# A change to a kernel

A Trainium2 kernel in raw Bass. Each change is traced through the code before it is run; then its result is given, and at the end why.

## The inputs

From the reference program:

~~~python
D_MODEL = 1024
BATCH = 1
SEQ = 512
DEPTH = 2
N_MEM = 256
N_MIXERS = 2
N_A = (DEPTH + 1) // 2
N_B = DEPTH // 2
MIX_WIDTH = D_MODEL
MEM_HEADS = 4
MEM_HEAD_DIM = MIX_WIDTH // 4 // MEM_HEADS
MEM_WIDTH = MEM_HEADS * MEM_HEAD_DIM
MIXER_WIDTH = MIX_WIDTH - MEM_WIDTH
GLA_HEADS = 4
GLA_DV = MIXER_WIDTH // GLA_HEADS
GLA_DK = GLA_DV // 2
GLA_HK = GLA_HEADS * GLA_DK
GLA_GATE_RANK = 16
GLA_GATE_TAU = 16.0
GLA_CHUNK = 64
GLA_IN = 2 * GLA_HK + MIXER_WIDTH + GLA_GATE_RANK + MEM_WIDTH + MIX_WIDTH
DIL_GROUPS = ((128, 1), (512, 4), (2048, 16))
DIL_HEADS = 6
DIL_HEAD_DIM = MIXER_WIDTH // DIL_HEADS
DIL_IN = len(DIL_GROUPS) * 3 * MIXER_WIDTH + MEM_WIDTH + MIX_WIDTH
ROPE_THETA = 500000.0
ROPE_DIM = DIL_HEAD_DIM // 4
NORM_EPS = 1e-6
CTX_LEN = 256
GRID_W = 64
HG_WIDTH = D_MODEL // 2
HG_DIM = 128
HG_HEADS = HG_WIDTH // HG_DIM
CHUNK = 64
DA_WIDTH = D_MODEL // 4
DA_HEADS = 4
DA_V = DA_WIDTH // DA_HEADS
DA_QK = DA_V // 2
Q_BLOCK = 128
FT_GROUPS = 4
def setup_inputs(seed=0):
    out = dict(first_inputs(seed))
    for name, value in second_inputs(seed + 1).items():
        if name != "x":
            out[name + "_2"] = value
    return out
def setup_inputs(seed=0):
    import zlib
    import numpy as np
    out = dict(_drawn_inputs(seed))
    spreads = {}
    factors = {'mem_norm_w': 8.0,
     'norm_w': 2.813,
     'b_gate': 2.694,
     'gla_norm_w': 5.505,
     'norm_g_2': 3.02,
     'hg_lb_logits_2': 8.0,
     'hg_onorm_2': 8.0,
     'da_subln_2': 8.0}
    for name, (base, spread) in spreads.items():
        noise = np.random.default_rng([zlib.crc32(name.encode()), seed]).standard_normal(out[name].shape)
        drawn = base * np.exp(spread * noise) if base else spread * noise
        out[name] = __import__('jax').numpy.asarray(drawn.astype(out[name].dtype))
    for name, factor in factors.items():
        out[name] = (out[name] * factor).astype(out[name].dtype)
    return out
~~~

## The kernel

This version passes the check below. Parts that the changes do not touch are left out, as marked.

~~~python
import math
import itertools
from collections import Counter
from contextlib import ExitStack
import numpy as np
import concourse.bass as bass
from concourse import mybir
F32 = mybir.dt.float32
F32R = mybir.dt.float32r
BF16 = mybir.dt.bfloat16
U16 = mybir.dt.uint16
U32 = mybir.dt.uint32
# ... lines 13 to 36 left out
def shape_tables():
# ... lines 38 to 40 left out
        lo, hi = CW[name]
# ... lines 42 to 67 left out
    lv = np.zeros((128, 2, 8, 64))
# ... lines 69 to 97 left out
        self.steps, self.count = [], Counter()
    def add(self, kind, *key):
        self.count[kind] += 1
        self.steps.append((kind, self.count[kind], key))
        return self.count[kind]
class Ring:
    def __init__(self, *aps):
        self.aps, self.until, self.busy, self.i = list(aps), [() for _ in aps], [False] * len(aps), 0
    def full(self):
        return all(self.busy)
    def take(self):
        assert not self.full()
        while self.busy[self.i % len(self.aps)]:
            self.i += 1
        j = self.i % len(self.aps)
        self.i += 1
        self.busy[j] = True
        return j, self.aps[j], self.until[j]
    def done(self, j, *points):
        self.until[j], self.busy[j] = points, False
# ... lines 118 to 132 left out
        need = ACT_SET.get(func)
# ... lines 134 to 151 left out
    for _ in range(start):
        next(follow, None)
    due = 0
    for _ in lead:
# ... lines 156 to 159 left out
    for _ in follow:
# ... lines 161 to 163 left out
    for _ in lead:
# ... lines 165 to 171 left out
        self.slot, self.view, self.ready, self.until, self.loads = slot, view, ready, until, loads
class Proj:
    def __init__(self, out, pairs, need, until, copies, free, beside=None):
        self.beside = beside
        self.out, self.pairs, self.need, self.until, self.copies, self.free = out, pairs, need, until, copies, free
        self.n, self.done = 0, []
class Norm:
    def __init__(self, src, outs, col, g, b, need):
        self.src, self.outs, self.col, self.g, self.b, self.need = src, outs, col, g, b, need
        self.split, self.adds, self.los, self.tmps, self.n = len(outs) == 2, 0, 0, [], 0
        self.banks, self.until, self.hn = (0, 1, 2, 3), (), None
class Head:
    def __init__(self, K, V, nt, q, dirs, v, outs, bufs, pair, turn, out):
        self.K, self.V, self.nt, self.q, self.dirs, self.v, self.outs, self.b = K, V, nt, q, dirs, v, outs, bufs
        self.pair, self.turn, self.out, self.need, self.vneed = pair, turn, out, [], []
        self.state, self.q_ready, self.steps, self.lv, self.am, self.slots = {}, {}, [], {}, {}, {}
        self.cum, self.kt, self.dec, self.begun = {}, {}, {}, False
def build(nc, A, out, dump=None):
    with ExitStack() as ctx:
# ... lines 191 to 195 left out
        PS = ctx.enter_context(nc.psum_tensor("PS", [128, 8, 512], F32))[:, :, :]
# ... lines 197 to 206 left out
        MISC = sb("MISC", 128)
# ... lines 208 to 213 left out
        HNB = sb("HNB", 1024)
# ... lines 215 to 234 left out
        MX = EX[:, 0:2048].rearrange("p (i n) -> p i n", i=2)
        hk = lambda k: HT3[:, k, :]
        xt = lambda i: X3[:, i, :] if i < 4 else XC3[:, i - 4, :]
        NBG, GNW, SUBC, LB = MISC[0:96, 0:4], MISC[:, 4:7], MISC[:, 7:9], MISC[:, 9:11]
        LOW = MISC[:, 16:32].rearrange("p (d l a) -> p d l a", d=2, l=2)
        ONEM = MISC[:, 32:48].rearrange("p (d l a) -> p d l a", d=2, l=2)
# ... lines 241 to 253 left out
        bank = lambda b: PS[:, b, :]
        def banks(*ids):
            return Ring(*[bank(b) for b in ids])
        def pair(b):
            return PS[:, b:b + 2, :]
        P = Plan()
# ... lines 260 to 269 left out
        def fence():
            return P.add("fence")
        def load(src, kt, n, slot=None):
            if slot is None:
                slot = wturn[0] % 2
                wturn[0] += 1
            src = src if isinstance(src, list) else [(0, n, src)]
# ... lines 277 to 282 left out
        def load_flat(ap, cols):
            slot = wturn[0] % 2
            wturn[0] += 1
            wloads[slot] += 16
# ... lines 287 to 304 stand in the diff
            return p
        def eng_of(n):
            return "a" if n % 2 else "d"
        def tok(act_k, i, chunk, c0, n, ring, need, dst, eng, scale=None, free=(), K=8):
            j, bk, until = ring.take()
            p = proj_now(bk[:, 0:n], [(act_k(k)[:, 128 * i:128 * i + 128], chunk.view[:, k, c0:c0 + n]) for k in range(K)],
                         chunk, need, until, [(eng, dst, bk[:, 0:n], scale)], free)
            ring.done(j, *p.done)
            return p
        def feat(act_k, lo, hi, chunk, c0, m, ring, need, dst, eng, scale=None, free=(), K=8):
            j, bk, until = ring.take()
            p = proj_now(bk[0:m, 0:hi - lo], [(chunk.view[:, k, c0:c0 + m], act_k(k)[:, lo:hi]) for k in range(K)],
                         chunk, need, until, [(eng, dst, bk[0:m, 0:hi - lo], scale)], free)
# ... lines 318 to 321 left out
        def norm_begin(v):
            v.n = P.add("norm1", v)
            v.hn = v.hn or hn_bufs
        def norm_end(v):
            assert P.add("norm2", v) == v.n
            if v.b is not None:
# ... lines 328 to 354 left out
        th = norms([Norm(MX[:, i, :], [HT3], 128 * i, vec("mem_norm"), None, [("mem", 16)]) for i in range(2)])
# ... lines 356 to 399 left out
        def gate_job(wcols, ring, need, slots=(None,)):
# ... lines 401 to 415 left out
        def project_out(BRv, nb, tiles, gain, extra, W, copies, finish, need=None, r=None, between=None):
# ... lines 417 to 433 left out
            got = turned(tiles[0])
            for i in tiles:
                points, got = got, turned(i + 1) if i + 1 in tiles else None
                ps, bs = [], []
                for c, w in enumerate(W):
# ... lines 439 to 447 left out
                    bs.append(b)
# ... lines 449 to 455 left out
        def gates_applied(BRv):
            ns = [P.add("ga", BRv[:, i, :], G3[:, i, :]) for i in range(4)]
            return {i: ("ga_d", n) for i, n in enumerate(ns)}
        def modulation(l, half, b, slots, ahead=0, until=(), width=512):
            bk = bank(b)[:, 0:128]
            P.add("mod_0", bk, until)
            count = 6144 // width
            def chunk(c):
                return load(A["w_mod_2"][l][:, width * c:width * c + width], 8, width, slots[c])
            w = chunk(0)
            yield
            for c in range(count):
                n = P.add("mod_m", w, bk, P.count["mod_0"], width)
                wuntil[w.slot] = (("mod_m", n),)
                if ahead <= c < count - 1:
                    w = chunk(c + 1)
                yield
                P.add("mod_h", half, bk)
                yield
                P.add("mod_t", half, bank(b)[:, 128:256])
                yield
                P.add("mod_d", l, c, bank(b)[:, 128:256], width)
                yield
                if c < min(ahead, count - 1):
                    w = chunk(c + 1)
                yield
# ... lines 482 to 488 left out
        PBs, PTs = [ar.get(256) for _ in range(4)], [ar.get(256) for _ in range(4)]
# ... lines 490 to 494 left out
        gbufs = [dict(E=ar.get(512), KT=ar.get(384), SP=ar.get(8 * 192), A=ar.get(256)) for _ in range(2)]
        n = P.count["fence"]
# ... lines 497 to 500 left out
        th = norms([Norm(X3[:, i, :], [HT3], 128 * i, vec("norm"), None, [("x", 16)]) for i in range(4)])
        r = banks(0, 1, 2, 3, 4, 5, 6)
# ... lines 503 to 589 left out
        for _ in with_some(with_some(rounds(lanes), gates, 0.55), mods, 1.2):
            pass
        for _ in itertools.chain(gates, mods):
# ... lines 593 to 596 left out
        tr = banks(0, 1)
        ths = []
        def then_normed(i, ps, bs):
            v = Norm(X3[:, i, :], [HT3], 128 * i, vec("norm", 8), None, [*ps[0].done, *ps[1].done, gated[3]])
            v.banks = (2, 3)
            ths.append(v)
# ... lines 603 to 609 left out
        def rec_bufs(K, V, nt, nd, mask, early, late, products, weights, decays):
            TT = 128 * nt
            def own(get):
                return dict(SP=[Ring(get(nt * V)) for _ in range(nd)], QH=[Ring(get(TT)) for _ in range(nd)], DEC=[Ring(decays.pop()) for _ in range(nd)])
            both = dict(KH=Ring(early(TT)), KT=[Ring(early(K * nt)) for _ in range(nd)], mask_need=mask)
            first = own(early)
            both.update(X=Ring(*[late(7 * 256) for _ in range(3)]), M=Ring(*[late(1024) for _ in range(2)], *products), A=Ring(*weights))
            second = own(late)
            both.update(mask=[late(256) for _ in range(nd)])
            return [dict(both, **first), dict(both, **second)]
        def prepare(H, before=None):
            K, V, nt, b = H.K, H.V, H.nt, H.b
            for d, (k, lg, rev, order) in enumerate(H.dirs):
                jk, kh, kh_until = b["KH"].take()
                jt, kt, kt_until = b["KT"][d].take()
                js, sp, sp_until = b["SP"][d].take()
                jq, qh, qh_until = b["QH"][d].take()
                jd, dec, dec_until = b["DEC"][d].take()
                H.kt[d], H.dec[d] = kt, dec
                H.state[d] = dict(sp=sp[0:K, 0:nt * V].rearrange("p (i n) -> p i n", n=V), until=sp_until, at={})
                H.slots[d] = (jt, js, jq, jd)
# ... lines 631 to 636 stand in the diff
                got = []
                for a in range(0, nt, 4):
                    e = min(nt, a + 4)
                    j, bk, until = H.turn.take()
                    m = P.add("hp3", H, d, a, e, kh, kt, bk, until, kt_until, ("hp_m", n))
                    H.turn.done(j, ("hp_v", m))
                    got.append(("hp_v", m))
                    yield
                b["KH"].done(jk, ("hp_t", m))
                H.state[d]["kt_ready"] = got[-1]
                H.steps += [(a, d) for a in range(nt - 1)]
            H.steps.sort()
            per = 512 // V
            for g0 in range(0, len(H.steps), per):
# ... lines 651 to 656 stand in the diff
                    order = H.dirs[d][3]
                    m = P.add("hp5", H, a, d, bk[0:K, V * s_:V * s_ + V], n)
                    H.state[d]["at"][order[a + 1]] = ("hp_u", m)
                    H.state[d]["last"] = ("hp_u", m)
                    b["KT"][d].done(H.slots[d][0], ("hp_g", n))
                    b["DEC"][d].done(H.slots[d][3], ("hp_u", m))
                H.turn.done(j, ("hp_u", m))
            if before:
                while not before.begun:
                    yield
                while H.pair.full():
# ... lines 668 to 677 left out
        def levels_begin(H, u):
            i, d = H.units[u]
            j, xb, until = H.b["X"].take()
            n = P.add("hl1", H, i, d, xb, until)
            H.lv[u] = dict(j=j, xb=xb, exped=("hl_e", n))
            H.begun = u + 1 == len(H.units)
        def levels_weigh(H, u):
            i, d = H.units[u]
            n = P.add("hl2", H, i, d, H.lv[u])
            H.lv[u]["weighed"] = [("hl_p", n), ("hl_q", n)]
        def levels_multiply(H, u):
            i, d = H.units[u]
            L = H.lv[u]
            L["jS"], L["S"], until = H.pair.take()
            n = P.add("hl3", H, i, d, L, until)
            L["multiplied"] = ("hl_m", n)
            H.b["X"].done(L["j"], ("hl_m", n))
        def levels_reduce(H, u):
            i, d = H.units[u]
            L = H.lv[u]
# ... lines 698 to 700 left out
            H.pair.done(L["jS"], ("hl_z", n))
            H.am.setdefault(i, []).append((jm, M, ja, Am, ("hl_r", n)))
        def output(H, i):
            j, bk, until = H.out.take()
            n = P.add("ho", H, i, bk, until)
            for jm, M, ja, Am, _ in H.am[i]:
                H.b["M"].done(jm, ("ho", n))
                H.b["A"].done(ja, ("ho", n))
            return i, n, j, bk
        def output_end(H, i, n, j, bk):
            m = P.add("hoe", H, i, bk, n)
            H.out.done(j, ("hoe", m))
        def recur(H):
            late = None
            nd = len(H.dirs)
            for u in range(len(H.units)):
                i, d = H.units[u]
                if u + 1 < len(H.units):
                    levels_weigh(H, u + 1)
                if u + 2 < len(H.units):
                    levels_begin(H, u + 2)
                yield
                if u + 1 < len(H.units):
                    levels_multiply(H, u + 1)
                yield
                levels_reduce(H, u)
                yield
                if d == nd - 1:
                    if late:
                        output_end(H, *late)
                    late = output(H, i)
                yield
            yield
            output_end(H, *late)
            for d in range(nd):
                H.b["SP"][d].done(H.slots[d][1], ("ho", late[1]))
                H.b["QH"][d].done(H.slots[d][2], ("ho", late[1]))
        def scale_cols(cols, l, j, gc):
            for who in range(2):
                n = P.add("cols", cols[who], modcol(l, j, who), gc)
            return cols, ("cols", n)
        def pieces_of(a, *widths):
# ... lines 743 to 749 left out
        qkT = [ar.get(6 * 512).rearrange("p (f n) -> p f n", f=6) for _ in range(2)]
        VV = [ar.get(4 * 384).rearrange("p (i n) -> p i n", i=4) for _ in range(2)]
        SGs, RTs = [ar.get(384) for _ in range(2)], [ar.get(192) for _ in range(2)]
        SBs, PTbs = [ar.get(1280) for _ in range(2)], [ar.get(1280) for _ in range(2)]
        P.add("ld", "dm", DM, A["k_const"][:, CW["dil"][0]:CW["dil"][1]], P.count["fence"], ())
        normed = [("norm_m", 2 * P.count["norm2"])]
        th = ths[3]
        wb = A["w_in_b"][0]
        dcs = con("drope").rearrange("p (c i n) -> p c i n", c=2, i=4)
        lring, oring = banks(3, 4), banks(7)
        tring = banks(5, 6)
        lring.until[:] = normed, out_until[4]
        tring.until[:] = out_until[5], out_until[6]
        oring.until[0] = out_until[7]
        SG, RT, SB, PTb = Ring(*SGs), Ring(*RTs), Ring(*SBs), Ring(*PTbs)
        sall, sall_until = PS[:, 0:3, :], [(*normed, *tr.until[0], *tr.until[1])]
        qk_done, qk_until = {}, [(), ()]
        def head_project(h):
            QK, V_ = qkT[h % 2], VV[h % 2]
            done, late = [], None
            free = qk_until[h % 2]
# ... lines 771 to 860 left out
        tring.until[1], oring.until[0] = r.until
# ... lines 862 to 950 left out
        for l in range(2):
            both = l == 0
            nt = 6 if both else 4
# ... lines 954 to 996 left out
            th = [*ths[5], *ths[order[-1]]]
# ... lines 998 to 1005 left out
            for who, (n, name, tiles0, off) in enumerate(((T, "k_dft", 0, 0), (TC, "k_dftc", 4, 512))):
# ... lines 1007 to 1019 left out
                for f in range(2):
                    j, bk, until = tring.take()
                    p = proj_now(bk[:, 0:n], [(cs64[:, 128 * c:128 * c + 128], PQ[:, c, f, 0:n]) for c in range(2)], None, ready, until,
# ... lines 1023 to 1025 left out
            fence()
            n, ar.at = P.count["fence"], base
            sets = []
            for b_ in range(2):
# ... lines 1030 to 1034 left out
                sets.append((t6[0], t6[1:3], t6[3:5], t6[5].rearrange("p (i n) -> p i n", i=6), t6[6].rearrange("p (i n) -> p i n", i=6)))
            w1, third = wslots[1], ar.get(768)
            sets.append((w1[:, 0:768], [w1[:, 768 * j:768 * j + 768] for j in (1, 2)], [w1[:, 768 * j:768 * j + 768] for j in (3, 4)],
                         third.rearrange("p (i n) -> p i n", i=6), BR[:, :, 384:512]))
            set_until = [(), (("spill", spilled[0]),), ()]
            early, beside = Arena(at=early_at), Arena(at=ar.at, size=early_at)
            def late(cols):
                return (beside if beside.at + cols <= early_at else early).get(cols)
            hb = rec_bufs(128, 128, 6, 2, ("mask", 32 * (l + 1)), early.get, late, [HNB],
                          [X[:, 3840:3968], X[:, 3968:4096], XC[:, 1664:1792], XC[:, 1792:1920]], [XC[:, 1920 + 8 * j:1928 + 8 * j] for j in range(4)])
            for b_ in hb:
                for ring in b_["DEC"]:
# ... lines 1047 to 1065 stand in the diff
                ws = [early_w[h]] if h in early_w else []
                def weights(n):
                    while len(ws) <= min(n, 4):
                        ws.append(load(pieces(h)[len(ws)], 8, 128, slots(h)[len(ws)]))
                    return ws[n] if n < 5 else None
                if slots is None:
                    w = load([(128 * j, 128, a) for j, a in enumerate(pieces(h)[:3])], 8, 384)
                    ws += [Chunk(w.slot, w.view[:, :, 128 * j:128 * j + 128], w.ready, w.until, ()) for j in range(3)]
                else:
# ... lines 1075 to 1136 stand in the diff
            filling = itertools.chain(project(0), prepare(heads[0]), project(1))
            due = [0]
            def fill(i, filling=filling, due=due, l=l):
                due[0] += FILL[l][i < 4]
                while due[0] >= 1:
                    due[0] -= 1
                    next(filling, None)
            attention_stage(l, [4, 5, 0, 1, 2, 3] if both else [0, 1, 2, 3], QKT, DV, BR, PAs, PTds, SQ, fill)
            for _ in filling:
                pass
            fence()
            for d in range(2):
                P.add("ld", "mask", hb[0]["mask"][d].bitcast(U16), A["k_mask"][:, 512 * d:512 * d + 512], P.count["fence"], ())
            levels_first(heads[0])
            split_slot()
            set_until[2] = wuntil[1]
            by_quarter = lambda h: [quarters[(5 * h + j) % 2] for j in range(5)]
# ... lines 1154 to 1160 stand in the diff
                for _ in projects[h]:
                    pass
            for _ in mods:
                pass
            join_slot()
            wuntil[1] = set_until[2]
            W = out_weights(A["w_out_2"][l])
            fence()
            n = P.count["fence"]
            P.add("ld", "spill", X, XSP[:, 0:4096], n, (("spill", spilled[0]),))
            spilled[0] += 16
            if both:
# ... lines 1173 to 1175 left out
            TT = 128 * nt
# ... lines 1177 to 1181 left out
            Yf = AR[:, 0:nt * 1024].rearrange("p (i n) -> p i n", i=nt)
# ... lines 1183 to 1186 left out
            tr = banks(0, 1)
# ... lines 1188 to 1209 left out
            th = norm_end(items[-1])
# ... lines 1211 to 1343 left out
        def pe_program(e):
            mm = lambda o, l, r, start, stop: e.o.matmul(o, l, r, start=start, stop=stop, skip_group_check=True)
            def turn(bk, ins):
# ... lines 1347 to 1353 left out
            def setup(n):
                e.wait_ge("const", CONST_N)
                turn(bank(0), [VR[0:VTOT, :], BR_[0:96, :], GR[0:4, 0:96], GR[0:5, 128:256]]).then_inc(sem("set_pe"))
            def fence(n):
                e.o.drain().then_inc(sem("fence"))
                e.wait_ge("fence", 4 * n)
            def norm2(n, v):
                for hf in range(2):
# ... lines 1362 to 1364 left out
                    e.wait_ge("norm_m", u - len(v.banks))
                    hn = v.hn[n % 2]
                    turn(bank(v.banks[(u - 1) % len(v.banks)]), [hn[:, 128 * (4 * hf + k):128 * (4 * hf + k + 1)] for k in range(4)]).then_inc(sem("norm_t"))
# ... lines 1368 to 1373 left out
            def pj1(n, p):
# ... lines 1375 to 1382 left out
            def ma_t(n, m):
                e.wait_ge("ma_e", n)
                e.wait_all(m.tb_until)
                turn(m.tb, [m.p[:, 128 * j:128 * j + 128] for j in range(2)]).then_inc(sem("ma_t"))
# ... lines 1387 to 1390 left out
            def turn_(n, t):
                e.wait_all(t.need)
                e.wait_all(t.until)
                turn(t.bk, t.ins).then_inc(sem("turn_p"))
            def mod_m(n, w, bk, zero, width):
                e.wait_ge(*w.ready)
                e.wait_ge("mod_0", zero)
                e.wait_ge("mod_d", n - 1)
# ... lines 1399 to 1404 left out
            def mod_t(n, half, t):
                e.wait_ge("mod_h", n)
                e.o.transpose(t, half, ident).then_inc(sem("mod_t"))
            def gl(n, h, bk, until, ready):
# ... lines 1409 to 1412 left out
            def hp3(n, H, d, a, b, kh, kt, bk, until, kt_until, ready):
                e.wait_ge(*ready)
                e.wait_all(until)
                turn(bk, [kh[0:H.K, 128 * i:128 * i + 128] for i in range(a, b)]).then_inc(sem("hp_t"))
            def hp4(n, H, some, bk, until):
                e.wait_all(H.vneed)
# ... lines 1419 to 1424 left out
            def hl3(n, H, i, d, L, until):
                k, rev = H.dirs[d][0], H.dirs[d][2]
                x3 = L["xb"][0:H.K, :].rearrange("p (l n) -> p l n", l=7)
                e.wait_all(L["weighed"])
# ... lines 1429 to 1439 left out
            def ho(n, H, i, bk, until):
# ... lines 1441 to 1458 left out
                m.then_inc(sem("ho"))
            def g3(n, g, bk, until):
                e.wait_ge("g_o", n)
                e.wait_all(until)
                turn(bk, [g.lg[:, 128 * i:128 * i + 128] for i in range(4)]).then_inc(sem("g_t"))
# ... lines 1464 to 1493 left out
            def qturn(n, ins, tb, until, ready, to, eng, free):
                e.wait_ge(*ready)
                e.wait_all(until)
                turn(tb, ins).then_inc(sem("qturn_p"))
# ... lines 1498 to 1503 left out
            def da_t(n, a, x, lo, hi, tb, until, eng):
                e.wait_ge("da_e", x)
                e.wait_all(until)
                turn(tb, [a.p[:, 128 * j:128 * j + 128] for j in range(lo, hi)]).then_inc(sem("da_t"))
# ... lines 1508 to 1529 left out
            def df_o(n, a):
                e.wait_ge("df_c", n)
                group(bank(5)[:, 256:320], [(a.t[:, 128 * j:128 * j + 128], a.v[j]) for j in range(a.nk)]).then_inc(sem("df_o"))
            def up(n, o, c, HH, ubank, spans, need, normed):
                e.wait_all(need)
                for sp_, (lo, hi) in enumerate(spans):
                    e.wait_all(normed[sp_] if len(spans) == 2 else normed[1])
# ... lines 1537 to 1554 left out
            return dict(setup=setup, fence=fence, norm2=norm2, pj0=pj0, pj1=pj1, ma_s=ma_s, ma_t=ma_t, ma_o=ma_o, turn=turn_, mod_m=mod_m, mod_t=mod_t,
                        gl=gl, hp3=hp3, hp4=hp4, hl3=hl3, ho=ho, g3=g3, g4=g4, g5=g5, g6=g6, qturn=qturn, da_s=da_s, da_t=da_t, da_o=da_o, rr=rr, df_s=df_s,
                        df_t=df_t, df_o=df_o, up=up, dn=dn, dump=dumped(e))
        def act_program(e):
            def rstd(st, n, count, name, v):
                e.wait_ge(name, v)
                e.activation(st[:, n:2 * n], st[:, 0:n], ACT.Ln, scale=1.0 / count, bias=eps).then_inc(sem(name))
                e.wait_ge(name, v + 1)
                e.activation(st[:, n:2 * n], st[:, n:2 * n], ACT.Exp, scale=-0.5).then_inc(sem(name))
            def setup(n):
# ... lines 1565 to 1572 left out
            def fence(n):
                e.o.drain().then_inc(sem("fence"))
                e.wait_ge("fence", 4 * n)
            def norm1(n, v):
# ... lines 1577 to 1582 left out
            def norm2(n, v):
                if v.split:
                    for hf in range(2):
                        e.wait_ge("norm_b", v.adds - 1 + hf)
                        e.wait_ge("norm_l", v.los - 2 + hf - 1)
# ... lines 1588 to 1593 stand in the diff
                        e.wait_all(p.free)
                        e.activation(to, bk, ACT.Copy, scale=1.0 if scale is None else scale).then_inc(sem("pj_a"))
            def ma_x(n, m):
# ... lines 1597 to 1600 left out
            def ga(n, b, g):
                e.activation(g, g, ACT.Silu).then_inc(sem("ga_a"))
            def turn_(n, t):
                if t.eng == "a":
                    e.wait_ge("turn_p", n)
                    for j, (to, bk, scale) in enumerate(t.copies):
                        c = e.activation(to, bk, ACT.Copy, scale=1.0 if scale is None else scale)
                    c.then_inc(sem("turn_a"))
            def gl(n, h, bk, until, ready):
# ... lines 1610 to 1617 left out
            def hp1(n, H, d, kh, kh_until, dec, dec_until, qh, qh_until):
# ... lines 1619 to 1625 left out
                e.activation(dec[0:H.K, 0:H.nt], end.rearrange("p i o -> p (i o)"), ACT.Exp).then_inc(sem("hp_d"))
                e.wait_all(qh_until)
                e.activation(qh, lg, ACT.Exp).then_inc(sem("hp_x"))
            def hp3(n, H, d, a, b, kh, kt, bk, until, kt_until, ready):
                K = H.K
# ... lines 1631 to 1640 left out
            def ho(n, H, i, bk, until):
                st = stat(12, 8, n)
                e.wait_ge("ho", n)
                e.wait_ge("hoe", n - 8)
# ... lines 1645 to 1666 left out
            def qturn(n, ins, tb, until, ready, to, eng, free):
                if eng == "a":
                    e.wait_ge("qturn_p", n)
                    e.wait_all(free)
# ... lines 1671 to 1721 left out
            def hg(n, lg, kf, ready, free):
                e.wait_ge(*ready)
                e.wait_all(free)
                e.activation(kf, lg, ACT.Sigmoid, scale=-1.0).then_inc(sem("hg_s"))
                e.activation(lg, lg, ACT.Sigmoid).then_inc(sem("hg_s"))
            def hq(n, q, ready):
                e.wait_ge(*ready)
                e.activation(q, q, ACT.Silu).then_inc(sem("hq"))
            def hl(n, lg, g):
                e.wait_ge("hg_l", g)
                e.activation(lg, lg, ACT.Ln).then_inc(sem("hl"))
            def hv(n, g, ready):
                e.wait_ge(*ready)
                e.activation(g, g, ACT.Silu).then_inc(sem("hv"))
            def cv(n, o, src, ready, until):
# ... lines 1737 to 1744 left out
                    gt_end(n, late, a_until)
            def gt_end(n, late, a_until):
                hi, lo, v, m, _ = late
# ... lines 1748 to 1754 stand in the diff
            tt, ts, stt, copy = e.o.tensor_tensor, e.o.tensor_scalar, e.o.scalar_tensor_tensor, e.o.tensor_copy
            def setup(n):
                e.wait_ge("set_pe", 1)
                bk = bank(0)
# ... lines 1759 to 1792 left out
                tt(LOW[:, :, 0, :], w[1], w[1], ALU.subtract).then_inc(sem("set_d"))
                tt(w[5], w[1], w[2], ALU.add).then_inc(sem("set_d"))
                e.wait_ge("set_d", 23)
                tt(LOW[:, :, 1, :], w[5], w[1], ALU.subtract).then_inc(sem("set_d"))
                e.wait_ge("set_d", 24)
                ts(ONEM, LOW, -1.0, 1.0, ALU.mult, ALU.add).then_inc(sem("set_d"))
            def fence(n):
                e.o.drain().then_inc(sem("fence"))
                e.wait_ge("fence", 4 * n)
            def norm1(n, v):
# ... lines 1803 to 1805 left out
            def norm2(n, v):
                for hf in range(2):
# ... lines 1808 to 1815 left out
                    tt(to, k3(bank(v.banks[(u - 1) % len(v.banks)])), gb, ALU.mult).then_inc(sem("norm_m"))
                    if v.b is not None:
# ... lines 1818 to 1820 left out
                if v.split:
                    for hf in range(2):
                        ks = slice(4 * hf, 4 * hf + 4)
                        hi, lo = (o[:, ks, v.col:v.col + 128] for o in v.outs)
# ... lines 1825 to 1830 stand in the diff
                        e.wait_all(p.free)
                        if scale == "add":
                            c = tt(to, bk, to, ALU.add)
                        elif scale is None:
# ... lines 1835 to 1838 left out
            def ma_x(n, m):
                st = stat(4, 8, n)
                e.wait_ge("ma_s", n)
                e.wait_ge("ma_f", n - 8)
# ... lines 1843 to 1845 left out
            def ma_t(n, m):
# ... lines 1847 to 1849 left out
                e.wait_ge("ma_t", n)
                e.wait_all(m.t_until)
                copy(m.t[:, 0:256], m.tb[:, 0:256]).then_inc(sem("ma_c"))
            def ma_f(n, m):
# ... lines 1854 to 1856 left out
                ts(m.o, m.ob[:, 0:64], st[:, 3:4], None, ALU.mult).then_inc(sem("ma_f"))
            def ga(n, b, g):
                e.wait_ge("ga_a", n)
                tt(b, b, g, ALU.mult).then_inc(sem("ga_d"))
            def turn_(n, t):
# ... lines 1862 to 1866 left out
            def mod_0(n, bk, until):
                e.wait_all(until)
                e.o.memset(bk, 0.0).then_inc(sem("mod_0"))
            def mod_h(n, half, bk):
                e.wait_ge("mod_m", n)
                e.wait_ge("mod_t", n - 1)
                copy(half, bk).then_inc(sem("mod_h"))
            def mod_d(n, l, c, t, width):
# ... lines 1875 to 1879 left out
                if width == 256:
                    tt(o, t4[:, 0:2], bb, ALU.add).then_inc(sem("mod_e"))
                    e.wait_ge("mod_e", c + 1)
                    tt(o, t4[:, 2:4], o, ALU.add).then_inc(sem("mod_d"))
                else:
                    tt(o, t4, bb, ALU.add).then_inc(sem("mod_d"))
            def gl(n, h, bk, until, ready):
# ... lines 1887 to 1893 left out
            def hp1(n, H, d, kh, kh_until, dec, dec_until, qh, qh_until):
                k, lg, rev, order = H.dirs[d]
                K, nt = H.K, H.nt
# ... lines 1897 to 1900 left out
                e.o.tensor_tensor_scan(o_, con("reset")[0:K, 0:128 * nt], o_, 0.0, ALU.mult, ALU.add).then_inc(sem("hp_c"))
                e.wait_ge("hp_c", n)
                e.wait_all(kh_until)
                tt(kh.rearrange("p (i n) -> p i n", n=128), end.broadcast_to([K, nt, 128]), b3, ALU.subtract).then_inc(sem("hp_s"))
# ... lines 1905 to 1918 left out
            def hl1(n, H, i, d, xb, until):
                k, lg, rev, order = H.dirs[d]
                K = H.K
# ... lines 1922 to 1932 left out
            def hl2(n, H, i, d, L):
# ... lines 1934 to 1939 left out
                m.then_inc(sem("hl_q"))
# ... lines 1941 to 1946 left out
                tt(M.rearrange("p (t n) -> p t n", t=2), L["S"], mk, ALU.mult).then_inc(sem("hl_z"))
# ... lines 1948 to 1951 left out
            def hoe(n, H, i, bk, o):
# ... lines 1953 to 1957 left out
                m.then_inc(sem("hoe"))
# ... lines 1959 to 2010 left out
            def qturn(n, ins, tb, until, ready, to, eng, free):
                if eng == "d":
                    e.wait_ge("qturn_p", n)
                    e.wait_all(free)
# ... lines 2015 to 2095 left out
            def df_o(n, a):
                e.wait_ge("df_o", n)
                copy(a.o, bank(5)[:, 256:320]).then_inc(sem("df_y"))
# ... lines 2099 to 2108 left out
            def qzero(n, q, free):
                e.wait_all(free)
                e.o.memset(q, 0.0).then_inc(sem("qzero"))
            def hg2(n, lg, kf, low, onem, g):
                e.wait_ge("hg_s", 2 * g - 1)
                ts(kf, kf, onem, None, ALU.mult).then_inc(sem("hg_k"))
# ... lines 2115 to 2118 left out
            def cv(n, o, src, ready, until):
# ... lines 2120 to 2127 left out
            def gt_end(n, late, a_until):
                hi, lo, v, m, _ = late
                e.wait_ge("gt_h", m)
                tt(lo, v, hi.bitcast(F32), ALU.subtract).then_inc(sem("gt_l"))
            def dn(n, o, ac, tk, bk, need, y, first, before):
                e.wait_ge("dn", n)
                if first:
                    copy(y, bk).then_inc(sem("dn_d"))
# ... lines 2136 to 2142 stand in the diff
        def pool_program(e):
            tt = e.o.tensor_tensor
            def fence(n):
                e.o.drain().then_inc(sem("fence"))
                e.wait_ge("fence", 4 * n)
# ... lines 2148 to 2150 left out
            def hl1(n, H, i, d, xb, until):
                k, lg, rev, order = H.dirs[d]
                K = H.K
# ... lines 2154 to 2164 left out
            def hl2(n, H, i, d, L):
# ... lines 2166 to 2171 left out
                m.then_inc(sem("hl_p"))
# ... lines 2173 to 2179 left out
        def sp_program(e):
            def setup(n):
# ... lines 2182 to 2190 left out
            def ld(n, name, to, src, fences, need):
                e.wait_ge("fence", 4 * fences)
                e.wait_all(need)
                e.o.dma_start(to, src).then_inc(sem(name), 16)
            def dump_(n, to, src, fences):
                e.wait_ge("fence", 4 * fences)
# ... lines 2197 to 2200 left out
            def stored(n):
                e.wait_ge("out", 64)
                e.wait_ge("dump", 16 * P.count["dump"])
# ... lines 2204 to 2229 left out
        for engine, wrap, program in ((nc.tensor, Queue, pe_program), (nc.scalar, ActQueue, act_program),
                                      (nc.vector, Queue, dve_program), (nc.gpsimd, Queue, pool_program), (nc.sync, Queue, sp_program)):
# ... lines 2232 to 2256 left out
~~~

## The check

Each version is built for the chip and then run in the instruction-level simulator with its race detector on. The run must end, and the outputs must be finite and agree with the reference within bounds. A version can fail by a data race, a semaphore race, a deadlock, NaN or inf, wrong values, a read of memory that it has not written, or a refusal by the build. The simulator fills memory that was never written with NaN and refuses most reads of bytes that still belong to an earlier tile.

## Change 1, to the kernel above

~~~diff
--- before.py
+++ after.py
@@ -287,18 +287,25 @@
             c = Chunk(slot, wslots[slot][:, 0:cols], (f"w{slot}", wloads[slot]), wuntil[slot], [(wslots[slot][:, 0:cols], ap)])
             P.add("load", c)
             return c
-        def proj(out_, pairs, chunk, need, until, copies, free=(), beside=None):
+        def proj(out_, pairs, chunk, need, until, copies, free=(), beside=None, hold=False):
             p = Proj(out_, pairs, [chunk.ready, *need] if chunk else list(need), until, copies, list(free), beside)
+            p.hold = hold
             P.add("pj0", p)
             yield p
             P.add("pj1", p)
             p.n = P.count["pj1"]
             if chunk:
                 wuntil[chunk.slot] = (("pj", p.n),)
-            for eng, *_ in copies:
+            if not hold:
+                count_copies(p)
+        def count_copies(p):
+            for eng, *_ in p.copies:
                 count = copies_a if eng == "a" else copies_d
                 count[0] += 1
                 p.done.append(("pj_" + eng, count[0]))
+        def proj_copies(p):
+            P.add("pjc", p)
+            count_copies(p)
         def proj_now(*a, **kw):
             for p in proj(*a, **kw):
                 pass
@@ -631,6 +638,7 @@
                 n = P.add("hp1", H, d, kh[0:K, 0:H.nt * 128], kh_until, dec, dec_until, qh[0:K, 0:nt * 128], qh_until)
                 H.cum[d] = ("hp_c", n)
                 yield
+                yield
                 n = P.add("hp2", H, d, kh[0:K, 0:128 * nt], qh[0:K, 0:128 * nt])
                 H.q_ready[d] = (qh, ("hp_p", n))
                 yield
@@ -651,6 +659,7 @@
                 some = H.steps[g0:g0 + per]
                 j, bk, until = H.turn.take()
                 n = P.add("hp4", H, some, bk, until)
+                yield
                 yield
                 yield
                 for s_, (a, d) in enumerate(some):
@@ -1047,19 +1056,19 @@
                     ring.until[0] = set_until[1]
             SQ = AR[:, early.at - 256:early.at]
             spans = [(0, 512), (512, 768)]
-            prr, early_w = banks(6, 7), {}
-            hpair, hturn, hout = Ring(pair(0), pair(2)), banks(4, 6) if both else banks(4, 6, 7), banks(5)
+            prr, early_w = Ring(bank(6)[:, 0:256], bank(6)[:, 256:512]), {}
+            hpair, hturn, hout = Ring(pair(0), pair(2)), banks(4) if both else banks(4, 7), banks(5)
             heads = []
             for h in range(4):
                 QF, KF, LG, VH, GH = sets[h % 3]
                 H = Head(128, 128, 6, QF, [(KF[0], LG[0], 0, [4, 5, 0, 1, 2, 3]), (KF[1], LG[1], 1, [5, 4, 3, 2, 1, 0])],
-                         [VH[:, i, :] for i in range(6)], list(range(nt)), hb[h % 2], hpair, hturn if h else prr, hout)
+                         [VH[:, i, :] for i in range(6)], list(range(nt)), hb[h % 2], hpair, hturn if h else banks(7), hout)
                 H.to = [BR[:, i, 128 * h:128 * h + 128] for i in range(nt)]
                 H.gate = [GH[:, i, :] for i in range(nt)]
                 heads.append(H)
             def pieces(h, w2=w2):
                 return [w2[:, c + 128 * h:c + 128 * h + 128] for c in (1536, 2048, 0, 512, 1024)]
-            def project(h, prep=iter(()), prr=prr, slots=None, both=both, l=l, sets=sets, heads=heads, th=th, set_until=set_until):
+            def project(h, prr=prr, slots=None, both=both, l=l, sets=sets, heads=heads, th=th, set_until=set_until):
                 QF, KF, LG, VH, GH = sets[h % 3]
                 H = heads[h]
                 free = set_until[h % 3]
@@ -1075,62 +1084,64 @@
                     weights(1)
                 if not both:
                     P.add("qzero", QF[:, 512:768], free)
-                qn = 768 if both else 512
-                def one(n, sp1, o, got, last):
-                    lo, hi = sp1
+                qn, owed = 768 if both else 512, []
+                def settle():
+                    if owed:
+                        j, p, got = owed.pop()
+                        proj_copies(p)
+                        prr.done(j, *p.done)
+                        got += p.done
+                def one(n, lo, last, o, got):
                     j, bk, until = prr.take()
                     w = weights(n)
-                    for p in proj(bk[:, 0:hi - lo], [(w.view[:, k, :], hk(k)[:, lo:hi]) for k in range(8)], w, th, until,
-                                  [("a", o[:, lo:hi], bk[:, 0:hi - lo], None)], free):
-                        if hi - lo == 512:
-                            yield
-                    prr.done(j, *p.done)
-                    got += p.done
+                    p = proj_now(bk, [(w.view[:, k, :], hk(k)[:, lo:lo + 256]) for k in range(8)], w, th, until,
+                                 [("a", o[:, lo:lo + 256], bk, None)], free, hold=True)
+                    settle()
+                    owed.append((j, p, got))
                     if slots and last:
                         weights(n + 2)
-                    yield
-                zs, qs = [], []
+                zs, qs, vs = [[], []], [], []
+                for n, o, got, m in ((0, LG[0], zs[0], 768), (1, LG[1], zs[1], 768), (2, QF, qs, qn)):
+                    for lo in range(0, m, 256):
+                        one(n, lo, lo + 256 == m, o, got)
+                        yield
+                settle()
+                yield
                 for d in range(2):
-                    for sp1 in spans:
-                        yield from one(d, sp1, LG[d], zs, sp1 is spans[-1])
-                q_spans = spans if both else spans[:1]
-                for sp1 in q_spans:
-                    yield from one(2, sp1, QF, qs, sp1 is q_spans[-1])
-                for d in range(2):
-                    P.add("hg", LG[d], KF[d], zs[2 * d + 1], free)
+                    P.add("hg", LG[d], KF[d], zs[d][-1], free)
                 nq = P.add("hq", QF[:, 0:qn], qs[-1])
-                n = P.count["hg"]
-                yield
-                for d in range(2):
-                    P.add("hg2", LG[d], KF[d], LOW[:, d, l, h:h + 1], ONEM[:, d, l, h:h + 1], n - 1 + d)
+                ng = P.count["hg"]
                 if slots is None:
                     w = load([(128 * j, 128, a) for j, a in enumerate(pieces(h)[3:])], 8, 256)
                     ws += [Chunk(w.slot, w.view[:, :, 128 * j:128 * j + 128], w.ready, w.until, ()) for j in range(2)]
                 yield
-                for d in range(2):
-                    P.add("hl", LG[d], n - 1 + d)
-                H.need += [("hl", P.count["hl"]), ("hg_k", n), ("hq", nq)] + ([] if both else [("qzero", P.count["qzero"])])
                 for i in range(6):
+                    if i == 1:
+                        for d in range(2):
+                            P.add("hg2", LG[d], KF[d], LOW[:, d, l, h:h + 1], ONEM[:, d, l, h:h + 1], ng - 1 + d)
+                    if i == 3:
+                        for d in range(2):
+                            P.add("hl", LG[d], ng - 1 + d)
+                        H.need += [("hl", P.count["hl"]), ("hg_k", ng), ("hq", nq)] + ([] if both else [("qzero", P.count["qzero"])])
                     j, bk, until = prr.take()
                     v, g = weights(3), weights(4)
                     x = lambda w, i=i: [(hk(k)[:, 128 * i:128 * i + 128], w.view[:, k, :]) for k in range(8)]
                     cv, cg = (("a", o[:, i, :], bk[:, 128 * a:128 * a + 128], None) for a, o in enumerate((VH, GH)))
                     if i < nt:
-                        p = proj_now(bk[:, 0:128], x(v) + x(g), v, [g.ready, *th], until, [cv, cg], free, bk[:, 128:256])
+                        p = proj_now(bk[:, 0:128], x(v) + x(g), v, [g.ready, *th], until, [cv, cg], free, bk[:, 128:256], hold=True)
                         wuntil[g.slot] = wuntil[v.slot]
                     else:
-                        p = proj_now(bk[:, 0:128], x(v), v, th, until, [cv], free)
-                    prr.done(j, *p.done)
-                    next(prep, None)
-                    if i % 3 == 2:
-                        next(prep, None)
+                        p = proj_now(bk[:, 0:128], x(v), v, th, until, [cv], free, hold=True)
+                    settle()
+                    owed.append((j, p, vs))
                     yield
+                settle()
                 if slots and h < 3:
                     early_w[h + 1] = load(pieces(h + 1)[0], 8, 128, slots(h + 1)[0])
-                H.vneed += [p.done[-1]]
-                P.add("hv", GH[:, 0:nt, :], p.done[-1])
+                H.vneed += [vs[-1]]
+                yield
+                P.add("hv", GH[:, 0:nt, :], vs[-1])
                 H.gneed = ("hv", P.count["hv"])
-                yield from prep
             def main(h, heads=heads, set_until=set_until):
                 yield from recur(heads[h])
                 set_until[h % 3] = (("hoe", P.count["hoe"]), ("ho", P.count["ho"]), ("hl_p", P.count["hl2"]), ("hl_q", P.count["hl2"]))
@@ -1154,7 +1165,7 @@
             early_w.clear()
             early_w[2] = load(pieces(2)[0], 8, 128, by_quarter(2)[0])
             preps = [prepare(heads[h + 1], heads[h]) for h in range(3)] + [iter(())]
-            projects = [project(h, prr=hturn, slots=by_quarter) for h in (2, 3)] + [iter(())] * 2
+            projects = [project(h, slots=by_quarter) for h in (2, 3)] + [iter(())] * 2
             mods = modulation(1, XC[:, 1536:1664], 7, ["q2"] * 24, 24, width=256) if both else iter(())
             for h in range(4):
                 together(with_some(with_some(main(h), mods, MODS[h]), projects[h], PROJECTS[l][h]), preps[h], RATE[l][h], 1)
@@ -1588,6 +1599,9 @@
                         hi = v.outs[0][:, 4 * hf:4 * hf + 4, v.col:v.col + 128]
                         e.activation(hi, k3(v.tmps[hf]), ACT.Copy).then_inc(sem("norm_h"))
             def pj1(n, p):
+                if not p.hold:
+                    pjc(n, p)
+            def pjc(n, p):
                 for eng, to, bk, scale in p.copies:
                     if eng == "a":
                         e.wait_ge("pj", p.n)
@@ -1748,7 +1762,7 @@
                 e.wait_ge("gt_m", m)
                 e.wait_all(a_until)
                 e.activation(hi, v, ACT.Copy).then_inc(sem("gt_h"))
-            return dict(setup=setup, fence=fence, norm1=norm1, norm2=norm2, pj1=pj1, ma_x=ma_x, ga=ga, turn=turn_, gl=gl, hp1=hp1, hp3=hp3,
+            return dict(setup=setup, fence=fence, norm1=norm1, norm2=norm2, pj1=pj1, pjc=pjc, ma_x=ma_x, ga=ga, turn=turn_, gl=gl, hp1=hp1, hp3=hp3,
                         hl1=hl1, ho=ho, g1=g1, g3=g3, g6=g6, qturn=qturn, da_x=da_x, da_t=da_t, fnorm=fnorm, rr=rr, an=an, rs=rs, df_x=df_x, df_t=df_t, df_q=df_q,
                         hg=hg, hq=hq, hl=hl, hv=hv, cv=cv, gt=gt, gt_end=gt_end, dump=dumped(e))
         def dve_program(e):
@@ -1825,6 +1839,9 @@
                         e.wait_ge("norm_h", v.los - 1 + hf)
                         tt(lo, k3(v.tmps[hf]), hi.bitcast(F32), ALU.subtract).then_inc(sem("norm_l"))
             def pj1(n, p):
+                if not p.hold:
+                    pjc(n, p)
+            def pjc(n, p):
                 for eng, to, bk, scale in p.copies:
                     if eng == "d":
                         e.wait_ge("pj", p.n)
@@ -2136,7 +2153,7 @@
                 else:
                     e.wait_ge("dn_d", before)
                     tt(y, y, bk, ALU.add).then_inc(sem("dn_d"))
-            return dict(setup=setup, fence=fence, norm1=norm1, norm2=norm2, pj1=pj1, ma_x=ma_x, ma_t=ma_t, ma_f=ma_f, ga=ga, turn=turn_, mod_0=mod_0, mod_h=mod_h, mod_d=mod_d,
+            return dict(setup=setup, fence=fence, norm1=norm1, norm2=norm2, pj1=pj1, pjc=pjc, ma_x=ma_x, ma_t=ma_t, ma_f=ma_f, ga=ga, turn=turn_, mod_0=mod_0, mod_h=mod_h, mod_d=mod_d,
                         gl=gl, hp1=hp1, hp2=hp2, hp5=hp5, hl1=hl1, hl2=hl2, hl4=hl4, hoe=hoe, gz=gz, g1=g1, g2=g2, g4=g4, g5=g5, g7=g7, rope_d=rope_d, rope_a=rope_a, qturn=qturn,
                         da_x=da_x, da_t=da_t, da_o=da_o, fnorm=fnorm, rr_c=rr_c, rg=rg, rr=rr, cols=cols, an=an, rs=rs, df_x=df_x, df_w=df_w, df_o=df_o, df_q=df_q,
                         df_f=df_f, qzero=qzero, hg2=hg2, cv=cv, gt=gt, gt_end=gt_end, dn=dn, dump=dumped(e))
~~~

### Trace

1. The hunks, in order.
- `proj` gains `hold`. The copy counting moves to `count_copies`, and `proj_copies` adds a `pjc` step.
- `prepare` gets one more `yield` after `hp1` and one more after `hp4`.
- `prr` changes from banks 6 and 7 to the two 256-column halves of bank 6. `hturn` loses bank 6, leaving `banks(4)` for `both` and `banks(4, 7)` otherwise. Head 0 turns in `banks(7)`.
- `project` works in 256-column pieces with `owed` and `settle`, and `hg2`, `hl` and `hv` move. `prep` is gone.
- The later projects use `prr` instead of `hturn`.
- The ACT and DVE programs gain `pjc`, and `pj1` skips held projections.

2. New names. `pj1` on ACT calls `pjc(n, p)` when `not p.hold`, and both dicts list `pjc`. PE has no `pjc`, just as it has no `hg`, which is printed only for ACT, so a program may lack a kind. `p.hold` is set on every `Proj` made through `proj`. `proj_now` binds `p` in its loop and returns it.

3. Counting. Could `pj_a` values disagree with ACT order? `proj_copies` adds `pjc` and at once runs `count_copies`, so the count rises in the order in which ACT meets the copies. Non-held projections count right after `pj1`, also in ACT order. `pjc` waits on `("pj", p.n)`, fixed earlier when `pj1` was added. The numbers agree.

4. Ring occupancy in `one`.
- Trip 0 takes half A and `settle` finds nothing; A is owed.
- Trip 1 takes half B, so both are busy. `settle` adds A's copy and frees A; B is owed.
- Trip 2 takes A with `until` equal to A's `pj_a` point.
- For `both` there are 3+3+3 trips. The final `settle` frees the last one before `hg`.
- The six v/g trips repeat the pattern and end in `settle()`.
The assertion in `take` never meets two busy slots.

5. Could postponing the copies deadlock? PE on trip n+1 waits for the copy of trip n-1, whose `pjc` was added before it. ACT's `pjc` for trip n waits for `pj` of trip n and for the points in `free`, which earlier steps set. Each new wait names a step added earlier, so these waits form no cycle.

6. Weights. With `slots`, `weights(n + 2)` reuses the quarter of piece n after its last `pj1`, and `wuntil[chunk.slot]` was set to that `pj`. A held copy reads PSUM and not weights, so postponing it does not matter. With `slots is None`, pieces 0 to 2 sit in one chunk and pieces 3 and 4 are loaded before the v/g loop. `early_w[h + 1]` follows the last projection. The loads keep their guards.

7. Data after the copies. `zs[0]` and `zs[1]` each end with three settled points, and `hg` waits on `zs[d][-1]`. `hq` waits on `qs[-1]`, settled earlier. `hg2` names `ng - 1 + d`, with `ng` taken after both `hg` adds; `hl` names the same values two trips after `hg2`. `H.need` is filled at i = 3, before `prepare` of that head begins: the fill chain finishes `project(0)` first, and `project(2)` is drained before `preps[1]`. `vs[-1]` is the last copy on ACT, so `hv` and `hp4` have their inputs. For `both` false, trips 4 and 5 copy only V, and `vs[-1]` still follows the last gate copy.

8. Turning banks. `hp4` holds its slot over three yields. Can another user call `take` on the one-bank `hturn`? Projections no longer use it, and a single `prepare` calls `done` before its next `take`. Bank 7 serves head 0 while filling; the `fence()` before the main loop separates that from `modulation` on bank 7 and from `banks(4, 7)`. The extra yields move issue positions without removing a wait. The drivers' bodies are partly left out.

9. Accumulation flags in shared bank 6. A `start` in half B clears the written bits of the whole bank. Half A's group has already finished in PE order, since `proj_now` issues a projection whole. Clearing bits leaves data alone, so A's sums survive. In a v/g trip the `beside` group follows the first; the `pj0` and `pj1` bodies on PE are partly left out.

10. Simultaneous access to bank 6. What orders trip n+1's matmuls against ACT's copy of trip n? Take trips 0 and 1 for LG[0]. Trip 0 writes `bank(6)[:, 0:256]` and raises `pj` to N. Trip 1's `until` for `bank(6)[:, 256:512]` is `()`, and its weight is ready, so PE starts eight matmuls over 256 columns at once. `settle` puts trip 0's copy on ACT with only `e.wait_ge("pj", p.n)`, that is N. ACT reads columns 0 to 255 while PE writes columns 256 to 511, in all four quadrants.

11. Does a later trip close this? Trip 2 waits for trip 0's copy and then writes half A, while the copy of trip 1 waits only for trip 1's `pj`. The same overlap returns, and again in the v/g loop. `th` and `free` order earlier users, not this pair. The Trainium skill's PSUM page says that a TensorE write and a ScalarE read in one bank and quadrant at once raise `PSUM_COLLISION`, disjoint columns included, and that synchronisation must go by bank rather than by address. Previously consecutive trips fell in different banks, 6 and 7 or 4 and 6. In `modulation`, which also shares one bank between two column ranges, `mod_m` waits on `("mod_d", n - 1)` before PE writes there again, so its accesses are ordered.

12. Weighing. Counting, ring slots, weight buffers and moved gate steps show no fault on the printed lines. The fault found is the unordered PE write beside the ACT read in bank 6, met in the first projection and inherent in every pair of held trips. The bytes themselves are disjoint, so a detector that compares only addresses would let it through and the values would come out right. That is the main uncertainty. The expected failure is a race reported as a PSUM bank conflict.

Verdict before the run: it fails with a data race (chance of passing: 45 in 100).

### Result

The version failed with a data race.

~~~text
PsumBankConflict: PSUM bank conflict (core 0): Activation READ(PS) and the earlier PE WRITE(PS) both use PSUM bank 6, partitions 0-31, and nothing orders them: the earlier instruction is PE instruction #2784 and engine Activation is only synchronized with PE instructions through #2776.
Prior Instruction I-3529 :  PE Matmult out=[dt.float32@PS_set+3328:[[4096, 128], [1, 256]]] in=[dt.float32@HT_57_set+5632:[[6144, 128], [1, 256]], dt.float32@WR_58_set+6784:[[8192, 128], [1, 128]]] start_tensor_calc=False stop_tensor_calc=True tile_size=(128, 128) tile_position=(0, 0)  update:S[s_pj]++1
Current Instruction I-14619 : ACT Activation wait:S[s_pj]>=172 out=[dt.float32@EX_60_set+2304:[[4096, 128], [1, 256]]] in=[dt.float32@PS_set+3072:[[4096, 128], [1, 256]], 0, 1, 0] func=ActivationFunctionType.Copy  update:S[s_pj_a]++1
~~~

## Trying a fix

Steps 10 and 11 found this fault. The PE `Matmult` writes `PS_set+3328`, half B of bank 6, while the Activation copy behind `s_pj>=172` reads `PS_set+3072`, half A; Activation knows PE only through #2776, not #2784. A repair must order each held copy before the next projection's write, in both loops.

~~~diff
--- before.py
+++ after.py
@@ -1057,5 +1057,5 @@
             SQ = AR[:, early.at - 256:early.at]
             spans = [(0, 512), (512, 768)]
-            prr, early_w = Ring(bank(6)[:, 0:256], bank(6)[:, 256:512]), {}
+            prr, early_w = Ring(bank(6)[:, 0:256]), {}
             hpair, hturn, hout = Ring(pair(0), pair(2)), banks(4) if both else banks(4, 7), banks(5)
             heads = []
@@ -1093,9 +1093,9 @@
                         got += p.done
                 def one(n, lo, last, o, got):
+                    settle()
                     j, bk, until = prr.take()
                     w = weights(n)
                     p = proj_now(bk, [(w.view[:, k, :], hk(k)[:, lo:lo + 256]) for k in range(8)], w, th, until,
                                  [("a", o[:, lo:lo + 256], bk, None)], free, hold=True)
-                    settle()
                     owed.append((j, p, got))
                     if slots and last:
@@ -1124,4 +1124,5 @@
                             P.add("hl", LG[d], ng - 1 + d)
                         H.need += [("hl", P.count["hl"]), ("hg_k", ng), ("hq", nq)] + ([] if both else [("qzero", P.count["qzero"])])
+                    settle()
                     j, bk, until = prr.take()
                     v, g = weights(3), weights(4)
@@ -1133,5 +1134,4 @@
                     else:
                         p = proj_now(bk[:, 0:128], x(v), v, th, until, [cv], free, hold=True)
-                    settle()
                     owed.append((j, p, vs))
                     yield
~~~

With one slot for bank 6, `settle` adds the owed copy and frees the slot before `take`, so the next projection's `until` is that copy's `pj_a` point. The copies stay held over a yield, and each engine keeps its step order, so every new wait names an earlier step and cannot close a cycle. The left-out `pj0` likely waits on `until`. The remaining risk is a second fault in the moved gate steps or the turning banks that this one hid. Chance of passing: 86 in 100.

The patched version passed the check.

The run confirms that the bank 6 conflict is gone and that the check finds no second fault behind it; it was not made on a chip. The patch cures the fault and keeps the held copies, but gives up the second slot and the overlap of a copy with the next matmuls. "A repair must order each held copy" is too strong: slots in different banks would also do. That `pj0` waits on `until` was a guess at left-out lines. No run tested either loop's hunks alone.

## Why change 1 failed

The deciding rule comes from the message and the Trainium skill's PSUM page: two engines that access one bank and quadrant at the same time collide even at disjoint columns. A chip would be harmed by `PSUM_COLLISION`, with reads that mostly return wrong data. Before the change, each slot of `banks(6, 7)` and `hturn` was a whole bank, so a slot's `until` covered the whole bank.

The trace in hindsight. The forecast was right. Steps 10 and 11 decided it, and step 10 traced the very pair reported. Its sentence that consecutive trips earlier fell in banks "6 and 7 or 4 and 6" goes too far: `hturn` also held bank 7 when `both` is false, and `prepare` took slots from it too, so two consecutive projections could meet in one bank. They were then ordered by that bank's `until`. The result settles step 12's doubt: the checker compares PSUM by bank, not only by address. Steps 8 and 9 leaned on partly left-out bodies (the drivers, and PE's `pj0` and `pj1`), but the finding did not need them. The failing run could not test the other closures, on counting, deadlock, weights and moved gate steps, beyond the failure. The patched version keeps those parts of the change, except that PE now waits for the copy of the trip just before, and it passed, which supports them.

To carry over. When a PSUM ring is changed from whole banks to column slices of one bank, check that any two accesses by different engines to the bank in the same quadrant are ordered, whichever slices they touch, because `until` kept per slice orders only that slice.
